# A change to a kernel

A Trainium2 kernel in Tile. Each change is traced through the code before it is run; then its result is given, and at the end why.

## The inputs

From the reference program:

~~~python
D_MODEL = 1024
BATCH = 1
SEQ = 512
DEPTH = 1
N_MEM = 256
D_FF = 2816
NORM_EPS = 1e-6
NEG_INF = -1e30
FORCE_SCORE = 1e4
NSA_HEADS = 8
NSA_GROUPS = 2
NSA_HPG = NSA_HEADS // NSA_GROUPS
NSA_HEAD_DIM = 64
CMP_BLOCK = 32
CMP_STRIDE = 16
CMP_HIDDEN = 256
SEL_BLOCK = 64
SEL_TOPK = 16
WINDOW = 512
WIN_QBLOCK = 128
SEL_QCHUNK = 16
REL_BUCKETS = 32
REL_MAX_DIST = 128
DN_HEADS = 4
DN_HEAD_DIM = 128
DN_CONV = 4
DN_CHUNK = 64
X_HEADS = 4
X_HEAD_DIM = 128
N_BRANCH = 3
NSA_Q = NSA_HEADS * NSA_HEAD_DIM
NSA_KV = NSA_GROUPS * NSA_HEAD_DIM
DN_W = DN_HEADS * DN_HEAD_DIM
X_W = X_HEADS * X_HEAD_DIM
IN_SPLITS = (NSA_Q, 6 * NSA_KV, 3 * NSA_HEADS, 3 * DN_W, DN_HEADS, DN_HEADS, DN_W, X_W)
IN_WIDTH = NSA_Q + 6 * NSA_KV + 3 * NSA_HEADS + 3 * DN_W + 2 * DN_HEADS + DN_W + X_W
kernel_name = "hybrid_nsa_deltanet_memory_macaron_block"
~~~

The reference program's inputs, by name, type and shape:

~~~text
x: float32 [1, 512, 1024]
mem: float32 [1, 256, 1024]
ffn1_pre_norm: float32 [1, 1024]
ffn1_w_gate: float32 [1, 1024, 2816]
ffn1_w_up: float32 [1, 1024, 2816]
ffn1_w_down: float32 [1, 2816, 1024]
ffn1_post_norm: float32 [1, 1024]
mix_pre_norm: float32 [1, 1024]
w_in: float32 [1, 1024, 3872]
cmp_pos_k: float32 [1, 32, 64]
cmp_pos_v: float32 [1, 32, 64]
cmp_k_w1: float32 [1, 2048, 256]
cmp_k_w2: float32 [1, 256, 64]
cmp_v_w1: float32 [1, 2048, 256]
cmp_v_w2: float32 [1, 256, 64]
rel_bias: float32 [32, 8]
dn_conv_w: float32 [1, 4, 1536]
dn_a_log: float32 [1, 4]
dn_dt_bias: float32 [1, 4]
dn_out_norm: float32 [1, 128]
mem_norm: float32 [1, 1024]
w_mem_kv: float32 [1, 1024, 1024]
w_branch_nsa: float32 [1, 512, 1024]
w_branch_dn: float32 [1, 512, 1024]
w_branch_mem: float32 [1, 512, 1024]
w_branch_gate: float32 [1, 1024, 3072]
w_out: float32 [1, 1024, 1024]
mix_post_norm: float32 [1, 1024]
ffn2_pre_norm: float32 [1, 1024]
ffn2_w_gate: float32 [1, 1024, 2816]
ffn2_w_up: float32 [1, 1024, 2816]
ffn2_w_down: float32 [1, 2816, 1024]
ffn2_post_norm: float32 [1, 1024]
~~~

## The kernel

This version passes the check below. Parts that the changes do not touch are left out, as marked.

~~~python
import contextlib
import math
import numpy as np
import concourse.bass as bass
import concourse.tile as tile
from concourse import mybir
from concourse._compat import with_exitstack
F32 = mybir.dt.float32
F32R = mybir.dt.float32r
BF16 = mybir.dt.bfloat16
I32 = mybir.dt.int32
AF = mybir.ActivationFunctionType
OP = mybir.AluOpType
AX = mybir.AxisListType
P = 128
D = 1024
KT = 8
TB = 4
SEQ = 512
NMEM = 256
DFF = 2816
FT = DFF // P
NH = 8
EPS = 1e-6
NEG = -1e30
RL, NJ = 640, 63
RC = RL + 16 * NJ
# ... lines 28 to 34 stand in the diff
        pool = lambda name, **k: ctx.enter_context(tc.tile_pool(name=name, **k))
        self.sp = pool("sp", bufs=2)
        self.cp = pool("cp", bufs=1)
        self.ring, self.ringi = None, 0
        self.nload, self.pool_every = 0, 0
        self.tp = pool("tp", bufs=2)
# ... lines 41 to 50 left out
        pw = self.bank("o", "warm")
        for _ in range(PRM.get("warm", 10)):
# ... lines 53 to 55 left out
        x = self.load_x(a["x"], tbs=(0, 1), c=slice(0, 512))
# ... lines 57 to 60 left out
        self.x0 = x
# ... lines 62 to 66 left out
    def mm(self, name="pmm"):
        return self.bank("mm", name)
    def bank4(self, i):
        return [self.bank(t, "acc_" + t) for t in (("mm", "mm", "o", "r"), ("e", "e", "s", "s"))[i]]
# ... lines 71 to 99 left out
        self.mmark = t.matmul(out, lh, rl, start=False, stop=last)
# ... lines 101 to 107 left out
        v.tensor_scalar(m, ss, float(scale), float(eps), op0=OP.mult, op1=OP.add)
# ... lines 109 to 118 left out
    RK = -0.5 * 0.375**3
# ... lines 120 to 122 left out
        v.tensor_scalar(m, s1, float(scale), s0, op0=OP.mult, op1=OP.add)
# ... lines 124 to 145 left out
    def norm(self, xs, tbs, spread=False, junk=()):
        nc = self.nc
        n = len(tbs)
        ss = self.sp.tile([P, n], F32, tag=f"ss{n}", name="ss")
# ... lines 150 to 159 left out
    def transp(self, xs, which, hi, lo, tbs, tags=("e",), ks=range(KT), full=None):
        nc = self.nc
        n = len(tbs)
        t = slice(tbs[0] * P, tbs[0] * P + n * P)
        for k0 in ks[::2]:
            pts = self.bank(tags[k0 // 2 % len(tags)], "ptr").rearrange("p (j t) -> p j t", j=2)
            for j in range(2):
                for i, b in enumerate(tbs):
                    nc.tensor.transpose(pts[:, j, i * P : (i + 1) * P], xs[b][:, (k0 + j) * P : (k0 + j + 1) * P], self.ident)
            for j in range(2):
                k, pt = k0 + j, pts[:, j]
                g = self.gpre[:, which, k : k + 1]
                i1 = nc.scalar.activation(hi[:, k, t], pt, AF.Copy, scale=g)
                i2 = nc.vector.scalar_tensor_tensor(lo[:, k, t], pt, g, hi[:, k, t].bitcast(F32), op0=OP.mult, op1=OP.subtract)
                if full:
                    nc.scalar.activation(full(k), pt, AF.Copy, scale=g)
        return i1, i2
    def normT(self, xs, which, hi, lo, tbs, tags=("e",)):
        self.norm(xs, tbs)
        self.transp(xs, which, hi, lo, tbs, tags)
# ... lines 180 to 186 left out
    def rowscale(self, xs, tbs, RB, engs, tag, after=None):
        nc = self.nc
        n = len(tbs)
        ss = self.sp.tile([P, n], F32, tag=f"ss{n}", name="ss")
# ... lines 191 to 211 left out
    def post_gain(self, gname, f, gb):
        self.nc.sync.dma_start(gb.rearrange("p h d -> p (h d)"), self.a[gname].partition_broadcast(P))
        if f != 1.0:
            self.nc.vector.tensor_scalar(gb, gb, float(f), None, op0=OP.mult)
        return gb
    def postnorm(self, acc, x, gb, sc, tbs, store, tmp, pre=None, s2=None, early=False):
        nc = self.nc
        n = len(tbs)
        pre = pre or {}
        if s2 is None:
            s2 = self.sp.tile([P, 2, n], F32, tag="s2", name="s2")
            self.sumsq(acc[0], s2, 0, n)
        else:
            s2 = s2[:, :, tbs[0] % s2.shape[2] :][:, :, :n]
        def gain(h):
            for i in range(n):
                if (h, i) not in pre:
                    t = pre[h, i] = tmp()
                    nc.vector.tensor_tensor(t, acc[h][i], gb[:, h], op=OP.mult)
        if early:
            gain(0)
        self.sumsq(acc[1], s2, 1, n)
        if early:
            gain(1)
        ss = self.sp.tile([P, n], F32, tag="ssp", name="ssp")
        nc.vector.tensor_tensor(ss, s2[:, 0], s2[:, 1], op=OP.add)
        r = self.rsqrt(ss, n, sc * sc / D, EPS, "rp")
        if sc != 1.0:
            nc.vector.tensor_scalar(r, r, float(sc), None, op0=OP.mult)
        gain(0)
        gain(1)
        for i, b in enumerate(tbs):
            for h in range(2):
                c = slice(h * 512, h * 512 + 512)
                nc.vector.scalar_tensor_tensor(x[b][:, c], pre[h, i], r[:, i : i + 1], x[b][:, c], op0=OP.mult, op1=OP.add)
            nc.sync.dma_start(store[b * P : (b + 1) * P], x[b])
    def ffn_tile(self, n, f, t, xh, xl, RB, H, banks=None, tags=("mm", "mm"), pre=None):
# ... lines 249 to 261 left out
            (nc.vector if w <= PRM["sgv"] else nc.gpsimd).tensor_tensor(sg[:, :r], sg[:, :r], RB, op=OP.mult)
# ... lines 263 to 265 left out
    S_A11, S_A12, S_A22, S_S3, S_S1, S_S4, S_S2 = range(7)
# ... lines 267 to 270 left out
    def fast_tokens(self, xh, xl, RB, room):
        nc, v = self.nc, self.nc.vector
        T4 = [P, 4, 256]
        b11, b21, b22, t1, t2, t3, t4, b12 = f = [room[:, 2 * i : 2 * i + 2].rearrange("p a (b t) -> p (a b) t", t=256) for i in range(8)]
# ... lines 275 to 289 left out
        def step(k, after=None):
            if k < 2:
                first = quarter((b11, b21)[k], k)
            elif k == 4:
                first = v.tensor_tensor(t1, b11, b12, op=OP.subtract)
                v.tensor_tensor(t3, b12, b22, op=OP.subtract)
            elif k == 5:
                first = v.scalar_tensor_tensor(t2, t1, -1.0, b22, op0=OP.mult, op1=OP.subtract)
                v.tensor_tensor(t4, t2, b21, op=OP.add)
            else:
                first = split(*((0, 5), (4, 1, 3), (6, 2))[k - 6])
            if after is not None:
                self.order(first, after)
        return step, full
    def fast_room(self, st):
        quads = [st.tile([P, 4, 512], F32, name=f"fq{i}") for i in range(2)]
        self.fr = quads, st.tile([P, 2, 512], F32, name="fs"), [st.tile([P, 256], F32, name=f"s7{i}") for i in range(2)]
# ... lines 307 to 310 left out
        self.sets = [self.fast_set([s])]
# ... lines 312 to 314 left out
    def hidden_parts(self, x1, n):
        dw = x1.enter_context(self.tc.tile_pool(name=f"dw{n}", bufs=1))
        new = lambda n, w, nm: dw.tile([P, n, w], F32R, name=nm)
        gb = dw.tile([P, 2, 512], F32, name="gb")
        lor = new(3, 512, "lor")
        l1 = new(FT // 2, 256, "Hl1")
        dw.tile([P, 7 * 256], F32, name="gap")
        self.wx = x1.enter_context(self.tc.tile_pool(name=f"wy{n}", bufs=1))
        self.own = 3
        new = lambda n, w, nm, d=x1.enter_context(self.tc.tile_pool(name=f"dv{n}", bufs=1)): d.tile([P, n, w], F32R, name=nm)
        hh, l0 = new(FT, 256, "Hh"), new(FT // 2, 256, "Hl0")
        return hh, [x[:, k] for x in (l0, l1) for k in range(FT // 2)], [lor[:, i] for i in range(3)], gb
    def fast_load(self, g, u, S, X):
# ... lines 328 to 341 left out
        for i, (x, c) in enumerate(((s, slice(3, 5)), (q[:, 2:], slice(5, 7)))):
# ... lines 343 to 345 left out
    def fast_tile(self, f, S, T, banks, s7, H, side=()):
        g, up = self.fast_prods(S, T, banks, s7, side=side)
        sg = self.tp.tile([P, SEQ], F32, tag="tmpa", bufs=2, name="sg")
        self.nc.scalar.activation(sg, g, AF.Silu)
        self.nc.vector.tensor_tensor(H[:, f], sg, up, op=OP.mult)
    def fast_prods(self, S, T, banks, s7, mid=(), side=()):
        nc, v, te = self.nc, self.nc.vector, self.nc.tensor
        hi, lo = S
        a, q7, g, u = banks
        a, q7, u = a[:, :256], q7[:, :256], u[:, :256]
        def prod(out, w, t, start=False):
            th, tl = T[t]
            for k in range(4):
                c = slice(k * P, k * P + P)
                wh, wl = hi[:, w, c], lo[:, w, c]
                m = lambda x, y, **kw: te.matmul(out, x, y, skip_group_check=True, **kw)
# ... lines 362 to 368 stand in the diff
        prod(q7, self.S_S3, self.T_T3, True)
        for f in mid[:1]:
            f()
        prod(a, self.S_S2, self.T_T2)
        nc.scalar.activation(u, a, AF.Copy, scale=-1.0)
        prod(g[:, :256], self.S_A12, self.T_B21)
        nc.scalar.copy(s7, q7)
        prod(a, self.S_S1, self.T_T1)
        nc.scalar.copy(g[:, 256:], a)
        prod(u, self.S_A22, self.T_T4)
# ... lines 379 to 381 left out
        v.tensor_tensor(up[:, 256:], s7, a, op=OP.subtract)
        v.tensor_tensor(up[:, :256], u, s7, op=OP.add)
        prod(g[:, 256:], self.S_S4, self.T_B22)
        return g, up
    def fast_phase(self, n, f0, xh, xl, RB, H, step, side=()):
        quads, sums, s7 = self.fr
        gu = lambda f: (self.a[f"ffn{n}_g"][f], self.a[f"ffn{n}_u"][f])
        banks = [[self.bank(t, "s" + t) for t in ("mm", "r" if i else "o", "e", "s")] for i in range(2)]
        for i in range(2):
            last = self.ffn_tile(n, f0 + i, slice(0, SEQ), xh, xl, RB, H, banks[i][2:])
            if not i:
                step(8, last)
        self.fast_load(*gu(f0 + 2), self.sets[0], (quads[0], sums))
        self.sets.append(self.fast_set([self.cp.tile([P, KT * SEQ], F32R, tag=g, name="f" + g) for g in ("xth", "xtl")]))
        self.fast_load(*gu(f0 + 3), self.sets[1], (quads[1], sums))
# ... lines 397 to 403 stand in the diff
        if p is None:
            p = self.mm("pfm")[:, : t.stop - t.start]
        n = 4 * len(ws)
        for k in range(n):
            wh, wl = ws[k // 4]
            c = slice((k % 4) * P, (k % 4) * P + P)
            self.mm3(p, wh[:, c], wl[:, c], xh[:, k, t], xl[:, k, t], k == 0, k == n - 1)
        return p
    def hsplit(self, H, Hh, Hl, k, t):
        return self.split(Hh[:, k], Hl[k], H[:, k, t])
    def down_half(self, Hh, Hl, wname, kts, tbs, acc, h, lor=(), step=None, t0=0):
        lag = len(lor) and len(lor) + 1
        ws = {}
        def mm(i, k):
            t = slice(tbs[i] * P - t0, tbs[i] * P - t0 + P)
            self.mm3(acc[i], Hh[:, k, t], Hl[k][:, t], *ws[k], k == 0, k == kts - 1)
        for k in range(kts):
            lo = lor[k - kts + lag - 1] if k > kts - lag else None
            ws[k] = self.wload(self.a[wname][h, k], lo=lo)
            if step:
                step(k)
            for i in range(1 if k >= kts - lag else len(tbs)):
                mm(i, k)
        for i in range(1, len(tbs)):
            for k in range(kts - lag, kts):
                mm(i, k)
    def weight_sums(self, w, n, cuts=4):
        g = self.nc.gpsimd
        nh = self.a[w].shape[1] // 2
        T = [self.dr.tile([nh, P, 512], F32, name=f"T{n}{i}") for i in range(4)]
# ... lines 434 to 444 stand in the diff
        pool = lambda name: x1.enter_context(self.tc.tile_pool(name=f"{name}{n}", bufs=1))
        dw = pool("dw")
        gb = dw.tile([P, 2, 512], F32, name="gb")
        self.sraw = [dw.tile([P, 4, 256], F32, name=f"sraw{i}") for i in range(2)]
        self.q7 = dw.tile([P, 2, 512], F32, name="q7")
        self.c2 = dw.tile([P, 2, 2, 512], F32, name="c2")
        lor = [dw.tile([P, 2, 512], F32R, name=f"lor{i}") for i in range(lors)]
        self.wx = None
        if lors < 4:
            self.wx = pool("wy")
            self.own = 6
        dv = pool("dv")
        ch = lambda nm: dv.tile([P, 4, 256], F32R, name=nm)
        sh2, sh3, sl2, sl3 = (ch(x) for x in ("sh2", "sh3", "sl2", "sl3"))
        if lors == 4:
            dv.tile([P, 128], F32, name="gap")
        dv = pool("dz")
        sl0, sl1, sh0, sh1 = (ch(x) for x in ("sl0", "sl1", "sh0", "sh1"))
        self.sring = [sh0, sh1, sh2, sh3], [sl0, sl1, sl2, sl3]
        return gb, lor
    def down7_banks(self):
        b4, c4 = self.bank8()
        return b4[:2], c4[:2], c4[2:], b4[2:]
    def down7_ring(self, los):
        rings = [self.cp.tile([P, KT, SEQ], t, tag=g, name=n) for t, g, n in ((F32, "xth", "ringr"), (F32R, "xtl", "ringh"))]
        two = lambda x: [x[:, i : i + 2] for i in range(0, x.shape[1], 2)]
        self.wring = two(rings[0]), two(rings[1]), los
    def down7(self, H, w, T, banks, done, ringed, lor=()):
# ... lines 473 to 475 left out
        sraw, q7, c2 = self.sraw, self.q7, self.c2
# ... lines 477 to 479 left out
        tt, st = v.tensor_tensor, v.scalar_tensor_tensor
        def s3(k, n):
# ... lines 482 to 484 left out
        def s2(k, n):
# ... lines 486 to 489 left out
        def s4(k, n):
# ... lines 491 to 527 left out
        for m, (acc, src, make, start, end, lag) in enumerate(seq):
# ... lines 529 to 536 left out
            def mm(i, k):
# ... lines 538 to 544 left out
            for g, ks in enumerate(groups):
                for k in ks:
                    if k in cuts:
# ... lines 548 to 552 left out
                        last = tt(low, f, hi.bitcast(F32), op=OP.subtract)
                        ops.update({k + i: (hi[:, i], low[:, i]) for i in range(n)})
                ws.update(weights(m, src, ks, lo.pop() if g >= hold and lo else None))
                for i in range(1 if g >= hold else 2):
                    for k in ks:
                        mm(i, k)
            if end and lag:
                end(0)
            for ks in groups[hold:]:
                for k in ks:
                    mm(1, k)
            for i in range(1 if lag else 0, 2) if end else ():
                end(i)
            done(m)
    def load_x(self, src, x=None, after=None, tbs=range(TB), c=slice(0, D)):
        if x is None:
            ts = [self.tp.tile([P, 2, D], F32, tag=t, name=t, bufs=1) for t in ("xa", "xb")]
            x = [ts[b // 2][:, b % 2] for b in range(TB)]
        for b in tbs:
            i = self.nc.sync.dma_start(x[b][:, c], src[b * P : (b + 1) * P, c])
            if after is not None:
                self.order(i, after)
        return x
    def order(self, later, earlier, how=mybir.DependencyClass.NoSync):
        d = mybir.DependencyInfo(how, mybir.DependencyReason.DATA)
        self.tc.add_manual_dep(getattr(later, "ins", later), getattr(earlier, "ins", earlier).name, d, reason="order")
# ... lines 579 to 592 stand in the diff
        self.mem_out(p, d[0][:, h * NMEM : (h + 1) * NMEM])
    def mem_out(self, p, d):
        t = self.tp.tile([P, 512], F32, tag="tmpb", name="mkv", bufs=2)[:, : p.shape[1]]
        self.nc.scalar.copy(t, p)
        self.nc.sync.dma_start(d, t)
    def mem_v(self, mh, ml, d):
        pv = [self.mm("pmv0"), self.mm("pmv1")]
        for k in range(KT):
            wh, wl = self.wload(self.a["mem_v"][0, k])
            for b in range(2):
                t = slice(b * P, b * P + P)
                self.mm3(pv[b], mh[:, k, t], ml[:, k, t], wh, wl, k == 0, k == KT - 1)
        for b in range(2):
            self.mem_out(pv[b], d[1][:, b * 512 : (b + 1) * 512])
    def tm_prod(self, wname, n, uh, ul):
        ps = [self.bank(t, "ptm") for t in ("mm", "mm", "o", "r")]
        for k in range(KT):
            wh, wl = self.wload(self.a[wname][k], n)
            for b in range(TB):
                t = slice(b * P, b * P + P)
                self.mm3(ps[b][:, :n], uh[:, k, t], ul[:, k, t], wh, wl, k == 0, k == KT - 1)
        return ps
    def in_vs(self, uh, ul, mp, vt):
        nc = self.nc
        sm = mp.tile([P, TB, 32], F32, name="sm")
        ps = self.tm_prod("w_vs", 288, uh, ul)
# ... lines 619 to 628 left out
    def dn_scalars(self, sm, mp):
# ... lines 630 to 656 left out
        gb = mp.tile([P, 32], F32, name="gbt")
# ... lines 658 to 703 left out
        ss = dp.tile([P, TB], F32, tag="dss", name="dss", bufs=4)
# ... lines 705 to 716 left out
        T = (dp if s else self.da).tile(T4, F32, tag="qkT"[s::2], name="qkT"[s::2], bufs=4 if s else 1)
# ... lines 718 to 760 left out
    def dn_subst(self, h, dp):
        nc, v, g = self.nc, self.nc.vector, self.nc.gpsimd
        NB = 16 * TB
# ... lines 764 to 767 left out
        B = self.da.tile([NB, 2, 16, 16], F32, tag="Bi", name="Bi", bufs=1)
# ... lines 769 to 802 left out
        T1 = []
        for i in range(2):
            p = psb("s", "pt1")[:, :, :64]
            T1.append(dp.tile(T4, F32, tag="T1", name="T1", bufs=2))
# ... lines 807 to 835 left out
        ps, po, S = R["p"], R["o"], R["S"]
# ... lines 837 to 844 left out
            (nc.scalar.copy if PRM.get("vnc", "s") == "s" else v.tensor_copy)(vns[i], ps[i][:, 1])
# ... lines 846 to 860 left out
        ss = dp.tile([P, 2, TB], F32, tag="oss", name="oss", bufs=2)
# ... lines 862 to 951 left out
                nc.tensor.matmul(d["ph"][64 * which : 64 * which + 64], Xs[which][:, m].rearrange("p g c -> p (g c)"),
                                 w1[:, k, which], start=m == 0, stop=m == 15)
# ... lines 954 to 1021 left out
    def q_stack(self, i, qT):
        nc = self.nc
        res = []
        for g in range(2):
            A = self.qa[:, 2 * (i % 2) + g]
# ... lines 1027 to 1052 left out
    def nsa_pt(self, Pm, ap_):
        nc, v, te = self.nc, self.nc.vector, self.nc.tensor
        Pm, after = Pm
        PT = ap_.tile([P, 1280], F32, tag="PT", name="PT", bufs=2)
# ... lines 1057 to 1066 left out
            q = (nc.scalar.copy if PRM.get("ptc", "svs")[bank] == "s" else v.tensor_copy)(dst, pt[:, :o])
# ... lines 1068 to 1109 left out
    def merge_tile(self, br, j, uh, ul, oh, ol, mg, first, gate=None, pair=None):
        nc, v = self.nc, self.nc.vector
        pg = gate if gate is not None else self.prod_fm(self.wload2(self.a["w_gate"][br * 8 + j]), uh, ul)
        t = self.tp.tile([P, SEQ], F32, tag="tmpa", bufs=2, name="tg")
        nc.scalar.activation(t, pg, AF.Tanh, scale=0.5)
        pp = pair if gate is not None else self.branch(br, j, oh, ol)
        if first:
            return v.scalar_tensor_tensor(mg[:, j], t, 1.0, pp, op0=OP.add, op1=OP.mult)
        t2 = self.tp.tile([P, SEQ], F32, tag="tmpb", bufs=2, name="tg2")
        v.scalar_tensor_tensor(t2, t, 1.0, pp, op0=OP.add, op1=OP.mult)
        return nc.gpsimd.tensor_tensor(mg[:, j], mg[:, j], t2, op=OP.add)
    def token_sums(self, k, uh, ul, tt, hi, lo):
        v = self.nc.vector
        q = lambda x, i, j: x[:, 4 * i : 4 * i + 4, 256 * j : 256 * j + 256].bitcast(F32)
        h, l = (lambda i, j: q(uh, i, j)), (lambda i, j: q(ul, i, j))
        op = lambda o, x, y, f: v.tensor_tensor(o, x, y, op=f)
        A, B = tt[:, 0], tt[:, 1]
        if k == 0:
            op(A, h(0, 0), h(0, 1), OP.subtract)
            op(B, l(0, 0), l(0, 1), OP.subtract)
            op(A, A, B, OP.add)
        elif k == 1:
            v.scalar_tensor_tensor(B, A, -1.0, h(1, 1), op0=OP.mult, op1=OP.subtract)
            op(B, B, l(1, 1), OP.subtract)
        elif k == 2:
            op(B, B, h(1, 0), OP.add)
            op(B, B, l(1, 0), OP.add)
        else:
            op(A, h(0, 1), h(1, 1), OP.subtract)
# ... lines 1139 to 1147 stand in the diff
            with contextlib.ExitStack() as x:
                if off:
                    x.enter_context(self.tc.high_priority(offset=off))
                task[t[0]](*map(int, t[1:]))
    def run(self):
        nc, tc, a = self.nc, self.tc, self.a
        dx1 = self.dr.tile([SEQ, D], F32, name="dx1")
        dx2 = self.dr.tile([SEQ, D], F32, name="dx2")
        with tc.tile_pool(name="f1", bufs=1) as fp, contextlib.ExitStack() as x1:
            x = self.x0
            xh, xl = self.xt()
            RB = self.cp.tile([P, 256], F32, name="RB")
            H = fp.tile([P, FT, SEQ], F32, name="H")
            pre, last, mark, early = {}, {}, {}, {}
            def feat(i, k):
                last[i] = self.transp(x, 0, xh, xl, (2 * i, 2 * i + 1), PRM["t0"], (2 * k, 2 * k + 1), full if i else None)
            def tile(f, i, tags):
                t = slice(256 * i, 256 * i + 256) if i < 2 else slice(0, 512)
                p = early.pop(f, None)
                mark[f, i] = self.ffn_tile(1, f, t, xh, xl, RB, H, p, (("mm", "mm"), ("o", "r"))[tags], p)
            def weights(f, i, c):
                pre[f, i, c] = self.wload(a["ffn1_" + "gu"[i]][f][:, c * 512 : c * 512 + 512])
            def half(f, c):
                if c == 0:
                    early[f] = [self.bank(t, "p" + n)[:, :256] for t, n in zip((("mm", "mm"), ("o", "r"))[f], "gu")]
                for i in (1, 0):
                    w = pre.pop((f, i, c))
                    for k in range(4 * c, 4 * c + 4):
                        j = slice(k % 4 * P, k % 4 * P + P)
                        self.mm3(early[f][i], w[0][:, j], w[1][:, j], xh[:, k, :256], xl[:, k, :256], k == 0, k == 7)
# ... lines 1178 to 1180 left out
            task = {
                "t": feat,
                "w": weights, "P": half,
                "x": lambda: self.load_x(a["x"], x, last[0][0], tbs=(2, 3)),
                "y": lambda: self.load_x(a["x"], x, tbs=(0, 1), c=slice(512, D)),
                "n": lambda: self.norm(x, (2, 3), junk=[H[:, i].bitcast(BF16) for i in (3, 4)]),
                "c": consts,
                "R": lambda i: self.rowscale(x, (2 * i, 2 * i + 1), RB, PRM["rs"][i], "es"[i], PRM["ra"][i] and last.get(i)),
                "F": tile,
            }
            with tc.tile_pool(name="wx0", bufs=1) as self.wx:
# ... lines 1192 to 1198 stand in the diff
                part(0)
                part(1)
                tile(3, 2, 0)
                step(4, mark[0, 1])
                step(5, mark[0, 1])
# ... lines 1204 to 1250 stand in the diff
            zg = self.tp.tile([P, TB, 4, P], F32, tag="xa", name="zg", bufs=1)
            odh = self.cp.tile([P, 4, SEQ], F32R, tag="mth", name="odh")
            odl = self.cp.tile([P, 4, SEQ], F32R, tag="mtl", name="odl")
            vt = big[:, :1024].rearrange("p (b c) -> p b c", b=TB)
            qT = mp.tile([P, 4, SEQ], F32, tag="qT", name="qT")
            qT = [qT[:, i] for i in range(4)]
            self.cw = mp.tile([P, 12, 4], F32, name="cw")
            self.dnog = mp.tile([P, 1], F32, name="dnog")
            def proj(dst, w, scale=1.0):
                p = self.prod_fm(self.wload2(w), uh, ul)
                nc.scalar.activation(dst, p, AF.Copy, scale=scale)
            with tc.tile_pool(name="cm", bufs=1) as cmp_, tc.tile_pool(name="da", bufs=1) as self.da, tc.tile_pool(name="dn", bufs=1) as dp:
                st, ys, Xs, R, E, sc = [{} for _ in range(4)], {}, {}, [{}, {}], {"cm": cmp_}, []
# ... lines 1264 to 1266 left out
                conv = lambda h, s: ys.update({(h, s): self.dn_conv(h, s, uh, ul)})
                task = {
                    "i": lambda: E.update(sm=self.in_vs(uh, ul, mp, vt)),
                    "w": small,
                    "a": lambda: sc.extend(self.dn_scalars(E["sm"], mp)),
                    "z": lambda: self.in_z(uh, ul, zg),
                    "c": conv,
                    "h": lambda h, s: self.dn_head(h, s, ys[h, s], sc, dp, st[h]),
                    "r": lambda h: self.dn_rows(h, sc, st[h]),
                    "l": lambda h: self.dn_lt(h, st[h], dp),
                    "k": lambda h: self.dn_qk(h, st[h], dp),
                    "b": lambda i: R[i].update(Dc=self.dn_subst(2 * i, dp)),
                    "e": lambda i: self.dn_double(2 * i, st, R[i]["Dc"], dp),
# ... lines 1280 to 1291 left out
            with tc.tile_pool(name="at", bufs=1) as ap_:
# ... lines 1293 to 1296 left out
                E, om, done = {}, [], set()
# ... lines 1298 to 1300 left out
                    E["mark"] = self.merge_tile(br, j, uh, ul, *src(br), mg, j not in done, **kw)
                    done.add(j)
                st = contextlib.ExitStack()
                am = st.enter_context(tc.tile_pool(name="am", bufs=1))
# ... lines 1305 to 1310 left out
                def mem_q(h):
                    E["G", h] = am.tile([P, SEQ], F32, tag="mq", name="mq", bufs=2)
                    proj(E["G", h], a["w_mq"][h])
                def mem_s(h, pr):
                    if pr == 0:
                        E["A", h] = am.tile([P, 2, SEQ], F32, tag="PT", name="PTm", bufs=2)
                    self.mem_soft(h, pr, E["G", h], mkT, E["A", h], am)
                def mem_o(h):
                    if not om:
                        om.extend(self.cp.tile([P, 4, SEQ], F32R, tag=t, name="o" + t) for t in ("mth", "mtl"))
                    self.mem_pv(h, E["A", h], mvt, *om)
                mem = {"L": load_mem, "G": mem_q, "A": mem_s, "U": mem_o}
                with tc.tile_pool(name="at2", bufs=1) as a2:
# ... lines 1324 to 1340 left out
                    task = {
# ... lines 1342 to 1351 left out
                with st, tc.tile_pool(name="ms", bufs=1) as ms:
                    sums, s7 = ms.tile([P, 2, 512], F32, name="msum"), ms.tile([P, 256], F32, name="ms7")
                    mset = self.fast_set([ms.tile([P, 2 * 7 * 512 + 64], F32R, name="mset")])
                    def homes():
                        hi = ap_.tile([P, 4 * 1024 + 64], F32R, tag="KA", name="uhi")
                        E["hi"] = [hi[:, o : o + 1024].rearrange("p (k t) -> p k t", k=4) for o in (0, 3104, 1024, 2048)]
                        E["lo"] = [t[:, i] for t in [self.tp.tile([P, 2, 4, 256], F32R, tag=t, name="u" + t, bufs=1) for t in ("xa", "xb")] for i in range(2)]
                        E["lo"][1] = ms.tile([P, 1056], F32R, name="ulo")[:, 32:].rearrange("p (k t) -> p k t", k=4)
                        E["tt"] = mp.tile([P, 2, 4, 256], F32, tag="qT", name="utt")
# ... lines 1361 to 1364 left out
                    def gates(br, j, br2, j2):
                        if "fq" not in E:
                            E["fq"] = mp.tile([P, 4, 512], F32, tag="qT", name="mfq")
                        w = self.a["w_gate"]
                        self.fast_load(w[br * 8 + j], w[br2 * 8 + j2], mset, (E["fq"], sums))
                    def pair(br, j, br2, j2):
                        q = lambda x, i, k: x[:, 4 * i : 4 * i + 4, 256 * k : 256 * k + 256]
                        T = [(q(uh, i, k), q(ul, i, k)) for i, k in ((0, 0), (1, 0), (1, 1))]
# ... lines 1373 to 1384 left out
                    mark = E["mark"]
                    self.pool_every = 0
                with tc.tile_pool(name="mo", bufs=1) as ap2:
# ... lines 1388 to 1392 left out
                    b4, c4 = self.bank8()
                    accs = [[b4[:2], b4[2:]], [c4[:2], c4[2:]]]
                    pres = iter([t[:, i] for t in self.pn_tiles() for i in range(4)])
                    xh, xl = self.xt()
                    E = {}
                    def down(i, h):
                        self.down_half(mgh, [mgl[:, k] for k in range(KT)], "w_out", KT, (2 * i, 2 * i + 1), accs[i][h], h)
                    def gain():
                        E["gb"] = self.post_gain("mix_post", 1.0, ap2.tile([P, 2, 512], F32, name="gb"))
                    def sums(i):
                        E["s", i] = self.sp.tile([P, 2, 2], F32, tag="s2", name="s2")
# ... lines 1404 to 1407 left out
                    task = {
# ... lines 1409 to 1416 left out
        with tc.tile_pool(name="f2", bufs=1) as fp, contextlib.ExitStack() as x1:
            H = fp.tile([P, FT, SEQ], F32, name="H")
            n = PRM["sf2"]
            st = contextlib.ExitStack()
            with st, contextlib.ExitStack() as sw:
                self.fast_homes(st.enter_context(tc.tile_pool(name="st2", bufs=1)))
                self.wx = sw.enter_context(tc.tile_pool(name="wx2", bufs=1))
                step, full = self.fast_tokens(xh, xl, None, H[:, FT - 16 :])
                m = {}
                for i, t in enumerate((slice(0, 256), slice(256, 512))):
                    for f in range(n):
                        m[f, i] = self.ffn_tile(2, f, t, xh, xl, None, H, None, ("o", "r") if f % 2 else ("mm", "mm"))
                        if not i and not f:
                            with tc.high_priority(offset=PRM.get("x2o", 0)) if PRM.get("x2o", 0) else contextlib.nullcontext():
                                self.transp(x, 3, xh, xl, (2, 3), PRM["t3"][1], full=full)
                step(0, m[1, 1])
                step(1, m[1, 1])
                m[2] = self.ffn_tile(2, 2, slice(0, SEQ), xh, xl, None, H)
                step(4, m[1, 1])
                step(5, m[1, 1])
                step(6, m[1, 1])
                m[3] = self.ffn_tile(2, 3, slice(0, SEQ), xh, xl, None, H)
                step(7, m[2])
                sw.close()
                self.wx = None
                self.fast_room(st.enter_context(tc.tile_pool(name="su2", bufs=1)))
                self.fast_phase(2, 4, xh, xl, None, H, step)
            gb, lor = self.down7_homes(2, x1, 4)
            x = []
            banks = self.down7_banks()
            lo4 = self.cp.tile([P, 4, 512], F32R, tag="mtl", name="lo4")
            self.down7_ring(lor + [lo4[:, :2], lo4[:, 2:]])
            pre = self.cp.tile([P, 4, 512], F32, tag="mth", name="pre")
            pre = iter([pre[:, i % 4] for i in range(8)])
            tmp = lambda: next(pre)
            def done(m):
# ... lines 1453 to 1462 stand in the diff
                if m == 6:
                    for i in range(2):
                        self.ending([banks[1][i], banks[2][i]], x, gb, i, self.out, tmp)
            self.down7(H, "ffn2_d", self.T2, banks, done, lambda m, k: m or k > 5)
def host_layout(i):
    def wA(w):
# ... lines 1469 to 1475 left out
    a["mem"] = i["mem"][0]
# ... lines 1477 to 1481 left out
    pre = [i["ffn1_pre_norm"][0], i["mix_pre_norm"][0], i["mem_norm"][0], i["ffn2_pre_norm"][0]]
    a["gains_pre"] = np.stack([g.reshape(KT, P).T for g in pre], axis=1)
# ... lines 1484 to 1488 left out
    vs = np.concatenate([kv[:, 3], kv[:, 5], w_in[:, 1280:1304], w_in[:, 2844:2848], w_in[:, 2840:2844]], axis=1)
    a["w_vs"] = vs.reshape(KT, P, 288)
# ... lines 1491 to 1545 left out
        if TAPS is None or (TAPS and name not in TAPS):
# ... lines 1547 to 1553 left out
~~~

## The check

Each version is built for the chip and then run in the instruction-level simulator with its race detector on. The run must end, and the outputs must be finite and agree with the reference within bounds. A version can fail by a data race, a semaphore race, a deadlock, NaN or inf, wrong values, a read of memory that it has not written, or a refusal by the build. The simulator fills memory that was never written with NaN and refuses most reads of bytes that still belong to an earlier tile. Tile gives a tile its slot at its first write; tiles of one tag take their slots in the order in which the code first writes them, while other ready work may be reordered; a deadlock over slots is found when the kernel is built.

## Change 1, to the kernel above

~~~diff
--- before.py
+++ after.py
@@ -28,7 +28,7 @@
 C_ID, C_TRI, C_NEG, C_LVL, C_EYE, C_END = 0, 128, 256, 384, 768, 1024
 M_BM, M_HB = 0, 8
 PAD = 88
-PRM = {'order': ['i', 'a', 'w', 'c01', 'h01', 'r0', 'c00', 'c10', 'c02', 'l0', 'h00', 'h02', 'c11', 'c12', 'k0', 'h10', 'c22', 'h12', 'h11', 'c21', 'r1', 'k1', 'l1', 'h21', 'h22', 'b0', 'e0', 'z', 'c20', 'r2', 'h20', 'c32', 'l2', 'c31', 'd00', 'k2', 'h31', 'r3', 'd01', 'l3', 'b1', 'd02', 'x0', 's00', 'e1', 'd10', 'c30', 'h32', 'x1', 'h30', 'd11', 's01', 's02', 's03', 'q3', 'p0', 'd12', 'o0', 'p1', 'k3', 'q0', 'p2', 'p3', 's10', 'p4', 'q1', 'p5', 's11', 'p6', 'p7', 's12', 's13', 'o1', 'q2', 'f'], 'dma': {'l': 'sync', 'b': 'sync', 'd': 'scalar', 'c': 'sync', 'r': 'sync'}, 'off': {'b0': 300, 'h31': 400, 'r1': 50, 'h32': 50, 'h11': 100, 'h12': 200, 'd10': 100, 'A01': 100, 'A10': 100, 'A11': 50, 'A20': 400, 'A31': 100, 'A21': 20, 'x0': 20, 'x1': 20, 'L': 200, 'S001': 400, 'S311': 400, 'A30': 100, 'r0': 400, 'd02': 20, 's11': 100, 'V20': 400, 'l3': 100, 'q1': 20, 'f': 100, 'l1': 50, 'h20': 100, 'h22': 100, 'r3': 50, 'P010': 50, 'y': 100, 'h02': 50, 'S101': 20, 'A00': 100, 'Q0': 50, 'Q1': 200, 'Q2': 50, 'Q3': 50, 'P110': 400, 'V31': 400, 'd01': 200, 'o0': 400, 'p0': 50, 'p2': 400, 'p4': 400, 'p5': 400, 'p6': 400, 'p7': 20, 'b1': 200, 'h01': 100, 'P201': 400, 'e0': 100, 'e1': 100, 'o1': 20, 'q0': 50, 'q2': 20, 'h21': 20, 'd11': 200, 'p3': 400, 'U0': 100, 'c11': 20, 's00': 200, 'P011': 400, 'M14': 200, 'c20': 50, 'k2': 20, 'M03': 20, 'V00': 400, 'V01': 400, 'V10': 400, 'V11': 400, 'V21': 400, 'V30': 400, 'l2': 200, 'h00': 400, 'G0': 20, 'S210': 20, 'P101': 200, 'i': 100, 'G2': 100, 'M11': 20, 'F2324': 200, 'S201': 100, 's12': 200, 'P301': 50, 'P311': 200, 'W3': 100}, 'ph': 'e', 'po': 'ss', 'xpd': (0, 1, 2), 'order2': ['K1', 'K0', 'B', 'M10', 'Q0', 'C0', 'Q1', 'S000', 'C3', 'S001', 'P000', 'P001', 'C1', 'S010', 'P010', 'C2', 'S011', 'V00', 'Q2', 'S101', 'S100', 'P011', 'S110', 'V01', 'M12', 'P100', 'W0', 'P101', 'S111', 'Q3', 'P110', 'M14', 'S200', 'V10', 'P111', 'S210', 'V11', 'P200', 'M15', 'S201', 'P201', 'S211', 'W1', 'V20', 'P211', 'P210', 'V21', 'S301', 'W2', 'S300', 'S311', 'P301', 'M11', 'P300', 'L', 'M13', 'S310', 'G2', 'V30', 'M16', 'G0', 'P311', 'P310', 'V31', 'W3', 'M17'], 'order0': ['d0', 'p0', 'n0', 't0', 'd1', 'k2', 'k0', 'p2', 'p3', 'n1', 'v', 'k3', 'k1', 't1'], 'order3': ['s2', 's3', 's7', 's6', 's5', 's1', 's0', 's4', 'd00', 'd01', 'd11', 'g', 'p0', 'd10', 'n0', 'p1', 't0', 'n1'], 't3': (('mm', 'r'), ('e', 's')), 'pool': {'W2': 2, 's13': 3, 'k0': 0, 'k1': 0, 'k2': 0, 'k3': 2, 'p3': 1, 'C0': 1, 'C1': 0, 'C2': 0, 'C3': 2, 'S310': 0, 'L': 3, 'd11': 3, 'p0': 1, 'p1': 1, 'p2': 1, 'p4': 2, 'p5': 1, 'p6': 1, 'p7': 1, 'S311': 0, 'h01': 1, 'h00': 2, 'h02': 0, 'h10': 0, 'h11': 0, 'h12': 0, 'h22': 0, 'h21': 2, 'h20': 0, 'h31': 0, 'h30': 3, 'h32': 0, 'i': 0, 'P011': 2, 'c21': 0, 'd01': 2, 'S000': 0, 'S001': 0, 'S010': 0, 'S011': 0, 'S100': 0, 'S101': 0, 'S110': 0, 'S111': 0, 'S200': 0, 'S201': 0, 'S210': 0, 'S211': 0, 'S300': 0, 'S301': 0, 'M24': 2, 'G2': 2, 'A01': 0, 'M10': 0, 'M15': 2, 'M12': 2, 'M14': 2, 'M13': 2, 'M17': 2, 'M11': 2, 'M16': 2, 'M23': 0, 'M27': 3, 'M01': 2, 'M00': 2, 'M03': 0, 'M07': 2, 'M06': 1, 'M22': 2, 'M04': 2, 'M20': 2, 'M26': 2, 'M02': 0, 'M21': 2, 'M25': 2, 'M05': 2, 'c11': 1, 'o1': 3, 'P000': 2, 'P001': 1, 'P010': 2, 'P100': 2, 'P101': 2, 'P110': 2, 'P111': 2, 'P200': 2, 'P201': 2, 'P210': 2, 'P211': 2, 'P301': 0, 'P300': 3, 'P310': 1, 'P311': 2, 'c12': 0, 'b1': 1, 'x0': 0, 'x1': 0, 'V21': 0, 'c30': 0, 'c01': 0, 'c02': 0, 'c00': 0, 'c10': 0, 'c22': 0, 'c20': 0, 'c31': 3, 'c32': 0, 's01': 3, 'A31': 0, 'd12': 0, 'y': 2, 'G0': 2, 'G1': 2, 'G3': 0, 'U3': 0, 'W3': 2, 'r1': 2, 's12': 3, 'U2': 0, 'Q0': 2, 'Q1': 2, 'Q2': 2, 'Q3': 1, 's00': 3, 's02': 2, 's03': 3, 's10': 2, 's11': 3, 'e1': 2, 'd00': 1, 'U0': 0, 'U1': 0, 'l2': 0, 'd02': 2, 'K1': 3, 'V11': 0, 'V00': 2, 'r2': 0, 'l3': 3, 'T3': 0, 'F0001': 0, 'A21': 3, 'q1': 3, 'o0': 0}, 'pool3': {'d00': 3, 'd01': 3, 'd10': 0, 'd11': 0, 'p1': 2, 't1': 3, 't0': 3, 's5': 2, 's7': 2, 's1': 2, 's0': 2, 's3': 2, 's6': 2, 's2': 2, 's4': 2, 'q0': 1}, 'pool0': {'t0': 2}, 'off0': {'p3': 20, 'n1': 50, 'k2': 200, 'k1': 20, 'p2': 100, 'p0': 400}, 'off3': {'s1': 20, 's5': 200, 'g': 50, 't0': 200, 'd10': 200, 'p0': 200, 'n0': 200}, 'tt': ('e', 's'), 'order_s': ['w000', 't00', 'w010', 't01', 'P00', 'w110', 'y', 'w100', 't03', 't02', 'P10', 'w011', 'w001', 'P01', 'w111', 'R0', 'w101', 'F000', 'P11', 'x', 'n', 't10', 't12', 'F200', 't11', 'F101', 't13', 'F110', 'B', 'F211', 'F011', 'c'], 't0': ('e', 's'), 'rs': ((0, 0), (0, 0)), 'ra': (1, 1), 'warm': 8, 'pools': {'F000': 0, 'F101': 0, 'F200': 0, 'F011': 0, 'F110': 0, 'F211': 0, 'w10': 0, 'w11': 1, 't00': 0, 't01': 0, 't02': 0, 't03': 0, 't13': 0, 't10': 0, 't11': 0, 't12': 0, 'w00': 0, 'w01': 0, 'w000': 0, 'P01': 0}, 'ptc': 'vvs', 'cva': 'v', 'offs': {'t13': 100, 'R1': 400, 't03': 20, 't02': 20, 'w001': 100, 'w110': 20, 'R0': 200, 'P11': 20}, 'vnc': 's', 'sp3': 0, 'hsc': 'vv', 'sf2': 2, 'psc': 'vvvv', 'sp1': 0, 'vbs': 'v', 't1c': 'vs', 'sgv': 256, 'nset': 1, 'order4': ['T0', 'A00', 'A01', 'T1', 'G1', 'T2', 'T3', 'F0001', 'M07', 'G3', 'D0001', 'A10', 'A11', 'F0203', 'A30', 'A31', 'U1', 'D0203', 'U0', 'A20', 'U3', 'A21', 'F0405', 'U2', 'D0405', 'F0620', 'D0620', 'F2122', 'D2122', 'F2324', 'D2324', 'F2526', 'D2526', 'M27'], 'gon2': 0}
+PRM = {'order': ['i', 'a', 'w', 'c01', 'h01', 'r0', 'c00', 'c10', 'c02', 'l0', 'h00', 'h02', 'c11', 'c12', 'k0', 'h10', 'c22', 'h12', 'h11', 'c21', 'r1', 'k1', 'l1', 'h21', 'h22', 'b0', 'e0', 'z', 'c20', 'r2', 'h20', 'c32', 'l2', 'c31', 'd00', 'k2', 'h31', 'r3', 'd01', 'l3', 'b1', 'd02', 'x0', 's00', 'e1', 'd10', 'c30', 'h32', 'x1', 'h30', 'd11', 's01', 's02', 's03', 'q3', 'p0', 'd12', 'o0', 'p1', 'k3', 'q0', 'p2', 'p3', 's10', 'p4', 'q1', 'p5', 's11', 'p6', 'p7', 's12', 's13', 'o1', 'q2', 'f'], 'dma': {'l': 'sync', 'b': 'sync', 'd': 'scalar', 'c': 'sync', 'r': 'sync'}, 'off': {'b0': 300, 'h31': 400, 'r1': 50, 'h32': 50, 'h11': 100, 'h12': 200, 'd10': 100, 'A01': 100, 'A10': 100, 'A11': 50, 'A20': 400, 'A31': 100, 'A21': 20, 'x0': 20, 'x1': 20, 'L': 200, 'S001': 400, 'S311': 400, 'A30': 100, 'r0': 400, 'd02': 20, 's11': 100, 'V20': 400, 'l3': 100, 'q1': 20, 'f': 100, 'l1': 50, 'h20': 100, 'h22': 100, 'r3': 50, 'P010': 50, 'y': 100, 'h02': 50, 'S101': 20, 'A00': 100, 'Q0': 50, 'Q1': 200, 'Q2': 50, 'Q3': 50, 'P110': 400, 'V31': 400, 'd01': 200, 'o0': 400, 'p0': 50, 'p2': 400, 'p4': 400, 'p5': 400, 'p6': 400, 'p7': 20, 'b1': 200, 'h01': 100, 'P201': 400, 'e0': 100, 'e1': 100, 'o1': 20, 'q0': 50, 'q2': 20, 'h21': 20, 'd11': 200, 'p3': 400, 'U0': 100, 'c11': 20, 's00': 200, 'P011': 400, 'M14': 200, 'c20': 50, 'k2': 20, 'M03': 20, 'V00': 400, 'V01': 400, 'V10': 400, 'V11': 400, 'V21': 400, 'V30': 400, 'l2': 200, 'h00': 400, 'G0': 20, 'S210': 20, 'P101': 200, 'i': 100, 'G2': 100, 'M11': 20, 'F2324': 200, 'S201': 100, 's12': 200, 'P301': 50, 'P311': 200, 'W3': 100}, 'ph': 'e', 'po': 'ss', 'xpd': (0, 1, 2), 'order2': ['K1', 'K0', 'B', 'M10', 'Q0', 'C0', 'Q1', 'S000', 'C3', 'S001', 'P000', 'P001', 'C1', 'S010', 'P010', 'C2', 'S011', 'V00', 'Q2', 'S101', 'S100', 'P011', 'S110', 'V01', 'M12', 'P100', 'W0', 'P101', 'S111', 'Q3', 'P110', 'M14', 'S200', 'V10', 'P111', 'S210', 'V11', 'P200', 'M15', 'S201', 'P201', 'S211', 'W1', 'V20', 'P211', 'P210', 'V21', 'S301', 'W2', 'S300', 'S311', 'P301', 'M11', 'P300', 'L', 'M13', 'S310', 'G2', 'V30', 'M16', 'G0', 'P311', 'P310', 'V31', 'W3', 'M17'], 'order0': {4: ['p2', 'n1', 't1'], 5: ['k0', 'k1'], 6: ['p0', 'p1', 'k2', 'n0', 'v', 'k3', 't0']}, 'order3': ['s2', 's3', 's7', 's6', 's5', 's1', 's0', 's4', 'd00', 'd01', 'd11', 'g', 'p0', 'd10', 'n0', 'p1', 't0', 'n1'], 't3': (('mm', 'r'), ('e', 's')), 'pool': {'W2': 2, 's13': 3, 'k0': 0, 'k1': 0, 'k2': 0, 'k3': 2, 'p3': 1, 'C0': 1, 'C1': 0, 'C2': 0, 'C3': 2, 'S310': 0, 'L': 3, 'd11': 3, 'p0': 1, 'p1': 1, 'p2': 1, 'p4': 2, 'p5': 1, 'p6': 1, 'p7': 1, 'S311': 0, 'h01': 1, 'h00': 2, 'h02': 0, 'h10': 0, 'h11': 0, 'h12': 0, 'h22': 0, 'h21': 2, 'h20': 0, 'h31': 0, 'h30': 3, 'h32': 0, 'i': 0, 'P011': 2, 'c21': 0, 'd01': 2, 'S000': 0, 'S001': 0, 'S010': 0, 'S011': 0, 'S100': 0, 'S101': 0, 'S110': 0, 'S111': 0, 'S200': 0, 'S201': 0, 'S210': 0, 'S211': 0, 'S300': 0, 'S301': 0, 'M24': 2, 'G2': 2, 'A01': 0, 'M10': 0, 'M15': 2, 'M12': 2, 'M14': 2, 'M13': 2, 'M17': 2, 'M11': 2, 'M16': 2, 'M23': 0, 'M27': 3, 'M01': 2, 'M00': 2, 'M03': 0, 'M07': 2, 'M06': 1, 'M22': 2, 'M04': 2, 'M20': 2, 'M26': 2, 'M02': 0, 'M21': 2, 'M25': 2, 'M05': 2, 'c11': 1, 'o1': 3, 'P000': 2, 'P001': 1, 'P010': 2, 'P100': 2, 'P101': 2, 'P110': 2, 'P111': 2, 'P200': 2, 'P201': 2, 'P210': 2, 'P211': 2, 'P301': 0, 'P300': 3, 'P310': 1, 'P311': 2, 'c12': 0, 'b1': 1, 'x0': 0, 'x1': 0, 'V21': 0, 'c30': 0, 'c01': 0, 'c02': 0, 'c00': 0, 'c10': 0, 'c22': 0, 'c20': 0, 'c31': 3, 'c32': 0, 's01': 3, 'A31': 0, 'd12': 0, 'y': 2, 'G0': 2, 'G1': 2, 'G3': 0, 'U3': 0, 'W3': 2, 'r1': 2, 's12': 3, 'U2': 0, 'Q0': 2, 'Q1': 2, 'Q2': 2, 'Q3': 1, 's00': 3, 's02': 2, 's03': 3, 's10': 2, 's11': 3, 'e1': 2, 'd00': 1, 'U0': 0, 'U1': 0, 'l2': 0, 'd02': 2, 'K1': 3, 'V11': 0, 'V00': 2, 'r2': 0, 'l3': 3, 'T3': 0, 'F0001': 0, 'A21': 3, 'q1': 3, 'o0': 0}, 'pool3': {'d00': 3, 'd01': 3, 'd10': 0, 'd11': 0, 'p1': 2, 't1': 3, 't0': 3, 's5': 2, 's7': 2, 's1': 2, 's0': 2, 's3': 2, 's6': 2, 's2': 2, 's4': 2, 'q0': 1}, 'pool0': {'t0': 2}, 'off0': {'p2': 200, 'p0': 400, 'p1': 100, 'n0': 50}, 'off3': {'s1': 20, 's5': 200, 'g': 50, 't0': 200, 'd10': 200, 'p0': 200, 'n0': 200}, 'tt': ('e', 's'), 'order_s': ['w000', 't00', 'w010', 't01', 'P00', 'w110', 'y', 'w100', 't03', 't02', 'P10', 'w011', 'w001', 'P01', 'w111', 'R0', 'w101', 'F000', 'P11', 'x', 'n', 't10', 't12', 'F200', 't11', 'F101', 't13', 'F110', 'B', 'F211', 'F011', 'c'], 't0': ('e', 's'), 'rs': ((0, 0), (0, 0)), 'ra': (1, 1), 'warm': 8, 'pools': {'F000': 0, 'F101': 0, 'F200': 0, 'F011': 0, 'F110': 0, 'F211': 0, 'w10': 0, 'w11': 1, 't00': 0, 't01': 0, 't02': 0, 't03': 0, 't13': 0, 't10': 0, 't11': 0, 't12': 0, 'w00': 0, 'w01': 0, 'w000': 0, 'P01': 0}, 'ptc': 'vvs', 'cva': 'v', 'offs': {'t13': 100, 'R1': 400, 't03': 20, 't02': 20, 'w001': 100, 'w110': 20, 'R0': 200, 'P11': 20}, 'vnc': 's', 'sp3': 0, 'hsc': 'vv', 'sf2': 2, 'psc': 'vvvv', 'sp1': 0, 'vbs': 'v', 't1c': 'vs', 'sgv': 256, 'nset': 1, 'order4': ['T0', 'A00', 'A01', 'T1', 'G1', 'T2', 'T3', 'F0001', 'M07', 'G3', 'D0001', 'A10', 'A11', 'F0203', 'A30', 'A31', 'U1', 'D0203', 'U0', 'A20', 'U3', 'A21', 'F0405', 'U2', 'D0405', 'F0620', 'D0620', 'F2122', 'D2122', 'F2324', 'D2324', 'F2526', 'D2526', 'M27'], 'gon2': 0}
 class Body:
     def __init__(self, ctx, tc, a, out, tap):
         self.tc, self.nc, self.a, self.out, self.tap = tc, tc.nc, a, out, tap
@@ -362,7 +362,7 @@
                 m(wh, th[:, k], start=start and k == 0, stop=False)
                 m(wl, th[:, k], start=False, stop=False)
                 self.mmark = m(wh, tl[:, k], start=False, stop=k == 3)
-            if side and w in (self.S_S3, self.S_S1):
+            if side and w in (self.S_S3, self.S_A12, self.S_S1, self.S_A22):
                 side.pop(0)()
         prod(a, self.S_A11, self.T_B11, True)
         nc.scalar.copy(g[:, :256], a)
@@ -397,7 +397,7 @@
         T = [(self.thi[i], self.tlo[i]) for i in range(7)]
         for f in range(f0 + 2, FT):
             i = f % 2
-            self.fast_tile(f, self.sets[i], T, banks[i], s7[i], H, [side.pop(0) for _ in range(2) if side])
+            self.fast_tile(f, self.sets[i], T, banks[i], s7[i], H, [side.pop(0) for _ in range(4) if side])
             if f + 2 < FT:
                 self.fast_load(*gu(f + 2), self.sets[i], (quads[i], sums))
     def prod_fm(self, ws, xh, xl, t=slice(0, 512), p=None):
@@ -434,11 +434,10 @@
         v = lambda x: x.rearrange("k p n -> (k p n)").rearrange("(r c) -> r c", c=1024)
         B = lambda i, j: v(self.a[w][j, nh * i : nh * i + nh])
         t1, t2, t3, t4 = map(v, T)
-        todo = ((t1, B(0, 1), 0), (t3, B(1, 1), 0), (t1, B(0, 0), 1), (t3, B(0, 1), 1), (t2, t3, 0), (t2, B(0, 0), 1), (t4, t2, 0), (t4, B(1, 0), 1))
+        todo = ((t3, B(1, 1), 0), (t1, B(0, 1), 0), (t3, B(0, 1), 1), (t1, B(0, 0), 1), (t2, t3, 0), (t2, B(0, 0), 1), (t4, t2, 0), (t4, B(1, 0), 1))
         def piece(o, x, add, c):
             i = g.dma_start(o[c], x[c], max_dma_last_dim=2048, **({"accum_op": OP.add} if add else {}))
-            if self.mmark is not None:
-                self.order(i, self.mmark, mybir.DependencyClass.Sync)
+            self.order(i, self.mmark, mybir.DependencyClass.Sync)
         r = nh * P * 512 // 1024 // cuts
         return T, [lambda s=s, c=slice(r * j, r * j + r): piece(*s, c) for s in todo for j in range(cuts)]
     def down7_homes(self, n, x1, lors):
@@ -579,14 +578,19 @@
     def xt(self):
         return (self.cp.tile([P, KT, SEQ], F32R, tag="xth", name="xth"),
                 self.cp.tile([P, KT, SEQ], F32R, tag="xtl", name="xtl"))
-    def mem_norm(self, after=None):
+    def gain7(self, name, f, gb):
+        i = self.nc.sync.dma_start(gb.rearrange("p h d -> p (h d)"), self.a[name].partition_broadcast(P))
+        self.order(i, self.mmark)
+        for h in range(2):
+            self.nc.vector.tensor_scalar(gb[:, h], gb[:, h], f * (1, -1)[h], None, op0=OP.mult)
+    def mem_norm(self, after=None, tags=("e",)):
         mh = self.cp.tile([P, KT, NMEM], F32R, tag="mth", name="mth")
         ml = self.cp.tile([P, KT, NMEM], F32R, tag="mtl", name="mtl")
         xm = self.tp.tile([P, 2, D], F32, tag="xa", name="xm", bufs=1)
         i = self.nc.sync.dma_start(xm, self.a["mem"].rearrange("(b p) d -> p b d", p=P))
         if after is not None:
             self.order(i, after)
-        self.normT([xm[:, 0], xm[:, 1]], 2, mh, ml, (0, 1))
+        self.normT([xm[:, 0], xm[:, 1]], 2, mh, ml, (0, 1), tags)
         return mh, ml
     def mem_k(self, h, mh, ml, d):
         p = self.prod_fm(self.wload2(self.a["mem_k"][h]), mh, ml, slice(0, NMEM))
@@ -1139,9 +1143,9 @@
             op(A, A, l(0, 1), OP.add)
             op(A, A, l(1, 1), OP.subtract)
         self.split(hi, lo, (A, B, B, A)[k])
-    def tasks(self, task, order, pool0="", key="", side=(), every=1):
+    def tasks(self, task, order, pool0="", key="", side=(), every=1, after=0):
         for n, t in enumerate(order):
-            if side and n % every == 0:
+            if side and n >= after and n % every == 0:
                 side.pop(0)()
             off = PRM.get("off" + key, {}).get(t, 0)
             self.pool_every = PRM.get("pool" + key, {}).get(t, 2 if pool0 and t[0] not in pool0 else 0)
@@ -1192,7 +1196,8 @@
                 dt, dc, load, part = self.bias_table([self.cp.tile([P, n], F32, tag=t, name="room") for t, n in (("mth", 4 * 504 + P + 32), ("mtl", 4 * 504))])
                 step, full = self.fast_tokens(xh, xl, RB, H[:, FT - 16 :])
                 task["B"] = load
-                self.tasks(task, PRM["order_s"], key="s")
+                T1, side = self.weight_sums("ffn1_d", 1, 11)
+                self.tasks(task, PRM["order_s"], key="s", side=side, after=7)
                 self.pool_every = 0
                 step(0, mark[1, 1])
                 step(1, mark[2, 1])
@@ -1204,47 +1209,45 @@
                 part(2)
                 part(3)
             self.wx = None
-            with tc.tile_pool(name="st1", bufs=1) as st:
-                self.fast_room(st)
+            with tc.tile_pool(name="st1", bufs=1) as st, tc.tile_pool(name="su1", bufs=1) as su:
                 self.fast_homes(st)
+                self.fast_room(su)
                 step(6, mark[0, 1])
                 step(7, mark[3, 2])
-                self.fast_phase(1, 4, xh, xl, RB, H, step)
-            Hh, Hl, lor, gb = self.hidden_parts(x1, 1)
-            mem, acc = [], []
+                self.fast_phase(1, 4, xh, xl, RB, H, step, side)
+                assert not side
+            gb, lor = self.down7_homes(1, x1, 3)
+            banks = self.down7_banks()
+            self.down7_ring(lor)
             tmp = lambda: self.tp.tile([P, 512], F32, tag="tmpb", bufs=2, name="pn")
             dmkv = self.dr.tile([2, P, 1024], F32, name="dmkv")
-            uh, ul = self.xt()
+            mem, E = [], {}
             def post(b):
-                i = b // 2
-                tbs = (b,) if i else (0, 1)
-                self.postnorm([h[b % 2 : b % 2 + len(tbs)] for h in acc[i]], x, gb, 1.0, tbs, dx1, tmp, early=i)
-            def down(i):
-                nonlocal x
-                def step(k):
-                    q = self.hsplit(H, Hh, Hl, k, slice(256 * i, 256 * i + 256))
-                    if k == 4 and not i:
-                        mem.extend(self.mem_norm(q))
-                    if k == 12 and not i:
-                        self.post_gain("ffn1_post", 0.5, gb)
-                    mark["d"] = q
-                for h in range(2):
-                    if not h:
-                        b4 = self.bank4(i)
-                        acc.append([b4[:2], b4[2:]])
-                    self.down_half(Hh, Hl, "ffn1_d", FT, (2 * i, 2 * i + 1), acc[i][h], h, lor if i and h else (), None if h else step, 256 * i)
-                if not i:
-                    x = self.load_x(a["x"], after=mark["d"])
+                if b == 2:
+                    acc, tbs = [[self.c2[:, h, i] for i in range(2)] for h in range(2)], (2, 3)
+                else:
+                    acc, tbs = [[banks[1][b]], [banks[2][b]]], (b,)
+                self.postnorm(acc, x, gb, 1.0, tbs, dx1, tmp, early=True)
             task = {
-                "d": down,
                 "p": post,
                 "n": lambda i: self.norm(x, (2 * i, 2 * i + 1), bool(PRM.get("sp1", 0) >> i & 1)),
-                "t": lambda i: self.transp(x, 1, uh, ul, (2 * i, 2 * i + 1), (("mm", "r"), ("e", "s"))[i]),
+                "t": lambda i: self.transp(x, 1, uh, ul, (2 * i, 2 * i + 1), ("o", "r")),
                 "k": lambda h: self.mem_k(h, *mem, dmkv),
                 "v": lambda: self.mem_v(*mem, dmkv),
             }
-            self.tasks(task, PRM["order0"], key="0")
-            self.pool_every = 0
+            def done(m):
+                nonlocal x, uh, ul
+                if m == 1:
+                    mem.extend(self.mem_norm(self.mmark, ("o", "r")))
+                if m == 2:
+                    self.gain7("ffn1_post", 0.5, gb)
+                    x = self.load_x(a["x"], after=self.mmark)
+                if m == 4:
+                    uh, ul = self.xt()
+                self.tasks(task, PRM["order0"].get(m, ()), key="0")
+                self.pool_every = 0
+            uh = ul = None
+            self.down7(H, "ffn1_d", T1, banks, done, lambda m, k: m and m < 5 or not m and k > 5, [x[:, i] for x in lor for i in range(2)][:3])
         self.wx = None
         with tc.tile_pool(name="mx", bufs=1) as mp:
             big = self.tp.tile([P, 2 * D], F32, tag="xb", name="big", bufs=1)
@@ -1453,10 +1456,7 @@
                 if m == 1:
                     x.extend(self.load_x(dx2, after=self.mmark))
                 if m == 2:
-                    i = self.nc.sync.dma_start(gb.rearrange("p h d -> p (h d)"), self.a["ffn2_post"].partition_broadcast(P))
-                    self.order(i, self.mmark)
-                    for h in range(2):
-                        nc.vector.tensor_scalar(gb[:, h], gb[:, h], 0.5 * self.RK * (1, -1)[h], None, op0=OP.mult)
+                    self.gain7("ffn2_post", 0.5 * self.RK, gb)
                 if m == 4:
                     for i in range(2):
                         self.ending([self.c2[:, 0, i], self.c2[:, 1, i]], x, gb, 2 + i, self.out, tmp)
~~~

### Trace

1. The diff, in order.
   - `PRM`: `order0` becomes a dict keyed 4, 5, 6, and `off0` changes.
   - `fast_prods`: four `side` hooks instead of two. `fast_phase`: pops up to four per tile.
   - `weight_sums`: swaps the t1/t3 order and drops the `mmark` None guard.
   - `gain7` is new. `mem_norm` gains `tags`. `tasks` gains `after`.
   - `run`, first FFN: `weight_sums("ffn1_d", 1, 11)` fills DRAM tiles T10..T13 through side work, and room moves to pool `su1`. The down projection becomes `down7` with `down7_homes(1, x1, 3)`, `down7_banks` and `down7_ring(lor)`. Postnorm, norm, transpose and memory work are called from `done(m)`.
   - Second FFN: calls `gain7`.

2. Side count. `todo` has 8 entries, times 11 cuts, giving 88 pieces. `order_s` has 32 entries. The condition `n >= after` with 7 starts at `w100` and ends at `c`, so n = 7..31 and 25 are popped. That leaves 63. `for f in range(f0 + 2, FT)` is 6..21, or 16 tiles. Fifteen tiles take 60 and the last takes 3. The comprehension tests `if side` on each trip, so no empty pop occurs. `assert not side` holds.

3. Hooks. Each tile calls `prod` with S3, A12, S1 and A22 once each, so four hooks consume four items. On f = 21 the list holds three and `if side and ...` skips the fourth. The second FFN passes `side=()`, which gives an empty list and no pops.

4. Can `self.mmark` be None at the first piece? Before n = 7, `P00` at n = 4 runs `half(0, 0)`. It calls `mm3`, whose printed line `self.mmark = t.matmul(...)` sets it. The guard is not needed on this path. In the first FFN's `done`, `mmark` comes from later matmuls and is set too.

5. Piece shape. `down_half` read `ffn1_d` as `[h, k]` with FT = 22, so nh = 11. A T tile viewed as rows of 1024 has 11*128*512/1024 = 704 rows, and r = 704/11 = 64. Slices run 0:64, 320:384 and finally 640:704, covering every row.
   Algebra: t3 = B11, t1 = B01, t3 += B01, t1 += B00, t2 = t3, t2 += B00, t4 = t2, t4 += B10. Only independent t1 and t3 entries changed places, so every source is complete before use.

6. Can an accumulating DMA overtake the plain copy to the same rows? The Trainium skill's DMA page says two DMAs on one queue are not ordered and that an accumulate needs the earlier DMA's semaphore. T comes from `self.dr.tile`, a tile of the DRAM pool, and both DMAs name it through `o[c]`. Tile therefore records write-after-write and emits the wait. The `t2 = t3` copy is tracked the same way, as are `down7`'s loads from T. This closes. Accumulate is issued from `nc.gpsimd`, the engine that supports it.

7. Names. `x` is bound in `run` before `done`, and `uh = ul = None` is in `run`'s scope, so `nonlocal x, uh, ul` compiles. The lambdas read `x`, `uh` and `ul` late. `done(2)` binds `x` before `p2` at m = 4. `done(4)` calls `self.xt()` before `t1`. `mem` is filled at m = 1 and read at 5 and 6. All of p0, p1, p2, n0, n1, t0, t1, k0..k3 and v occur once, as uh/ul and `dmkv` need.

8. Which result belongs to which token block? The second FFN's `done` reads `self.c2[:, 0, i], self.c2[:, 1, i]` for block 2+i at m = 4, and `banks[1][i], banks[2][i]` for block i at m = 6. The new `post(2)` uses `c2[:, h, i]` with tbs (2, 3) after m = 4. `post(0)` and `post(1)` use `banks[1][b]` and `banks[2][b]` after m = 6. Indices and times agree.

9. Sign and scale. The old code gave both halves 0.5. The second FFN uses 0.5*RK*(1, -1), RK being applied only with `ending`. `postnorm` uses a true `rsqrt`, so 0.5*(1, -1) undoes the negated second half without RK. The square sum ignores the sign. The gain DMA and both multiplies touch `gb` as a tile, so they are ordered.

10. Tags xa and xb. `xm` takes xa at m = 1, and `load_x` takes new xa and xb tiles at m = 2. The new x waits for the memory transposes, and nothing in `mem_norm` needs x. No cycle.

11. Tags xth and xtl. They hold `fxth`/`fxtl`, then `ringr`/`ringh`, then uh/ul at m = 4. The `ringed` predicate is true for m = 0 with k > 5 and for m = 1..4, and false for m = 5 and 6. Ring accesses thus end before `t1` first writes uh, in code order. Later weights do not go to the xth/xtl ring. The `lor` slices used for held weights at the end share tiles with the ring's lows, so they are tracked. How `wload` is handed the three lows is partly in left-out lines.

12. PSUM tags. `banks` holds all eight banks. `mem_norm` and the transposes want o and r, while `mem_k` and `mem_v` want mm. Does an accumulator outlive them? `seq` is left out. The printed ends leave only `banks[1]` and `banks[2]` read at m = 6. If an old tile lives longer, its slot is held until its last access, so no clobber follows. A cycle would need mm or the ring to depend on it through unseen lines.

13. `has_written`. Some fast products add to engine-written PSUM. In `fast_phase` the e and s banks first carry full `ffn_tile` outputs, and `prod` starts groups only in a and q7 (mm, o or r). So the bits of e and s enter `down7` as in the second FFN. `mem_norm` moved off e and leaves them alone.

14. Tag tmpb, bufs=2. `post(2)` has n = 2 and `early=True`. `gain(0)` fills both slots, then `sumsq(acc[1])`, then `gain(1)` wants two more. Does the third tile deadlock? The readers of `pre[0, i]` are the h = 0 updates of x. They need `r`, which needs the square sums and not `gain(1)`. That ready work may be placed first, freeing the slots. A tmpb scratch inside `sumsq` would close a cycle, and its lines are left out. Other unprinted scratch there is unknown.

15. Space. Above H the fast phase holds room 2*8192 + 4096 + 2*1024 = 22528 bytes, plus homes and a set in unseen lines. `down7_homes` needs gb 4096, sraw 8192, q7 4096, c2 8192, lor 12288 and eight chunks 32768, totalling 69632, plus `wy`. `hidden_parts` was 62464 plus `wy`. The total with `wy` cannot be formed. The fast phase's pools are closed before this one opens, and growth in the printed tiles is 7168 bytes.

16. Weighing. Counts, names, row cuts, signs and block mapping all close on printed lines. The riskiest new access is `postnorm` of two blocks with early gains on two tmpb slots. It closes because the h = 0 updates do not depend on `gain(1)`. A slot deadlock through unseen `sumsq` or `seq` lines is the remaining doubt. The forecast is that the version passes.

Verdict before the run: it passes the check (chance of passing: 77 in 100).

### Result

The version passed the check.

## Why change 1 passed

A near version produced NaN or inf:

~~~text
NonfiniteError: T13_115 has 65536 nan elements, 50%
~~~

From that version to this one:

~~~diff
--- before.py
+++ after.py
@@ -1198,5 +1198,5 @@
                 task["B"] = load
                 T1, side = self.weight_sums("ffn1_d", 1, 11)
-                self.tasks(task, PRM["order_s"], key="s", side=side, every=2, after=12)
+                self.tasks(task, PRM["order_s"], key="s", side=side, after=7)
                 self.pool_every = 0
                 step(0, mark[1, 1])
@@ -1216,5 +1216,6 @@
                 step(7, mark[3, 2])
                 self.fast_phase(1, 4, xh, xl, RB, H, step, side)
-            gb, lor = self.down7_homes(1, x1, 2)
+                assert not side
+            gb, lor = self.down7_homes(1, x1, 3)
             banks = self.down7_banks()
             self.down7_ring(lor)
~~~

The easiest break is a side piece that is never issued. `weight_sums("ffn1_d", 1, 11)` returns 8 × 11 = 88 pieces. With `after=7` the 32 entries of `order_s` pop 25. The 16 fast tiles then take up to four each, through `for _ in range(4) if side` and four hooks in `fast_prods`. Fifteen tiles use 60 and the last uses 3, so `assert not side` holds.

The near version had `every=2, after=12`: even n from 12 to 30, 10 pops. That leaves 78, and 16 × 4 = 64 are issued, so 14 are not. `todo` ends with the 11 adds of `(t4, B(1, 0), 1)`, preceded by the copies of `(t4, t2, 0)`. All 11 adds and the last 3 copies were missing. T13 is t4, by `name=f"T{n}{i}"`.

A piece is 64 × 1024 = 65536 elements, one k-chunk of 128 × 512. The message's 65536 NaN at 50% imply 131072 elements, likely a two-chunk load with one unwritten chunk. Chunks 8, 9 and 10 had no write. The eight written chunks also lacked their adds, so they would be wrong though finite.

The deciding rules are the issue count, from the code, and the NaN fill of unwritten memory, from the check. The difference in `lors`, 2 against 3, does not touch T13.

The trace in hindsight. The forecast was right. Step 2 decided it: 88 pieces, 25 popped in `order_s`, 63 left, all taken by 16 tiles; step 3 matched four hooks to four items and step 5 covered all 704 rows. Steps 11, 12, 14 and 15 left doubts over `wload`, `seq`, `sumsq` and the space total with `wy`, whose lines are left out; the pass settles these for the build and the simulator. Step 12 assumed that unseen lines close no cycle of banks, and step 14 that `sumsq` takes no tmpb scratch. Neither was shown by printed lines, and a chip run is not run.

To carry over. When producer DMAs are issued as side work from a list, count the pops over every loop, stride and start offset against the list's length before the first consumer. Leftover pieces are the last entries, here copies and adds into t4.
